# A change to a kernel

A Trainium2 kernel in Tile for eight cores. Each change is traced through the code before it is run; then its result is given, and at the end why.

## The inputs

From the reference program:

~~~python
D_MODEL = 1024
BATCH = 1
SEQ = 512
DEPTH = 2
HEAD_DIM = 64
ROPE_THETA = 10000.0
NORM_EPS = 1e-6
NEG_INF = -1e30
Q_BLOCK = 128
A_HEADS = 8
A_TOPK_MAX = 256
IDX_HEADS = 8
IDX_DIM = HEAD_DIM
B_HEADS = 4
B_VDIM = 2 * HEAD_DIM
SUBLN_EPS = 1e-5
C_HEADS = D_MODEL // HEAD_DIM
C_PATTERNS = ((128, 1), (512, 4), (2048, 16))
D_FF = ((8 * D_MODEL // 3 + 127) // 128) * 128
PLE_DIM = 256
N_EVEN = (DEPTH + 1) // 2
N_ODD = DEPTH // 2
EVEN_SPLITS = (
    A_HEADS * HEAD_DIM,
    HEAD_DIM,
    HEAD_DIM,
    IDX_HEADS * IDX_DIM,
    IDX_DIM,
    IDX_HEADS,
    2 * B_HEADS * HEAD_DIM,
    2 * B_HEADS * HEAD_DIM,
    B_HEADS * B_VDIM,
)
EVEN_IN = sum(EVEN_SPLITS)
EVEN_MIX_WIDTH = A_HEADS * HEAD_DIM + B_HEADS * B_VDIM
kernel_name = "hybrid_dsa_diff_dilated_macaron"
f32 = jnp.float32
_drawn_inputs = setup_float32
def setup_float32(seed: int = 0) -> dict:
    key = jax.random.key(0)
    ks = iter(jax.random.split(key, 32))
    def w(shape, fan_in):
        return jax.random.normal(next(ks), shape, f32) * (fan_in ** -0.5)
    def gain(shape):
        return 1.0 + 0.02 * jax.random.normal(next(ks), shape, f32)
    return {
        "x": jax.random.normal(next(ks), (BATCH, SEQ, D_MODEL), f32),
        "p": jax.random.normal(next(ks), (DEPTH, BATCH, SEQ, PLE_DIM), f32),
        "norm_ffn_a": gain((DEPTH, D_MODEL)),
        "ffn_a_wg": w((DEPTH, D_MODEL, D_FF), D_MODEL),
        "ffn_a_wu": w((DEPTH, D_MODEL, D_FF), D_MODEL),
        "ffn_a_wd": w((DEPTH, D_FF, D_MODEL), D_FF),
        "norm_mix": gain((DEPTH, D_MODEL)),
        "norm_ffn_b": gain((DEPTH, D_MODEL)),
        "ffn_b_wg": w((DEPTH, D_MODEL, D_FF), D_MODEL),
        "ffn_b_wu": w((DEPTH, D_MODEL, D_FF), D_MODEL),
        "ffn_b_wd": w((DEPTH, D_FF, D_MODEL), D_FF),
        "norm_ple": gain((DEPTH, D_MODEL)),
        "ple_gate": w((DEPTH, D_MODEL, D_MODEL), D_MODEL),
        "ple_proj": w((DEPTH, PLE_DIM, D_MODEL), PLE_DIM),
        "even_w_in": w((N_EVEN, D_MODEL, EVEN_IN), D_MODEL),
        "even_w_out": w((N_EVEN, EVEN_MIX_WIDTH, D_MODEL), EVEN_MIX_WIDTH),
        "diff_lambda_q1": 0.1 * jax.random.normal(next(ks), (N_EVEN, HEAD_DIM), f32),
        "diff_lambda_k1": 0.1 * jax.random.normal(next(ks), (N_EVEN, HEAD_DIM), f32),
        "diff_lambda_q2": 0.1 * jax.random.normal(next(ks), (N_EVEN, HEAD_DIM), f32),
        "diff_lambda_k2": 0.1 * jax.random.normal(next(ks), (N_EVEN, HEAD_DIM), f32),
        "diff_subln": gain((N_EVEN, B_VDIM)),
        "odd_w_in": w((N_ODD, D_MODEL, 3 * C_HEADS * HEAD_DIM), D_MODEL),
        "odd_w_out": w((N_ODD, C_HEADS * HEAD_DIM, D_MODEL), C_HEADS * HEAD_DIM),
        "final_norm": gain((D_MODEL,)),
    }
def setup_float32(seed=0):
    import zlib
    import numpy as np
    out = dict(_drawn_inputs(seed))
    spreads = {}
    factors = {'norm_ffn_a': 4.137,
     'norm_mix': 2.679,
     'norm_ffn_b': 6.581,
     'norm_ple': 64.0,
     'diff_subln': 19.969,
     'final_norm': 8.476}
    for name, (base, spread) in spreads.items():
        noise = np.random.default_rng([zlib.crc32(name.encode()), seed]).standard_normal(out[name].shape)
        drawn = base * np.exp(spread * noise) if base else spread * noise
        out[name] = __import__('jax').numpy.asarray(drawn.astype(out[name].dtype))
    for name, factor in factors.items():
        out[name] = (out[name] * factor).astype(out[name].dtype)
    return out
def setup_inputs():
    return {k: jnp.asarray(v).astype(jnp.bfloat16) for k, v in setup_float32(0).items()}
~~~

## The kernel

This version passes the check below. Parts that the changes do not touch are left out, as marked.

~~~python
import contextlib
import numpy as np
import ml_dtypes
from concourse import mybir
import concourse.bass as bass
F32 = mybir.dt.float32
F16 = mybir.dt.float16
BF16 = mybir.dt.bfloat16
ACT = mybir.ActivationFunctionType
ALU = mybir.AluOpType
AX = mybir.AxisListType
CORES = ("core_a", "core_b", "hbm")
T, D, NS, TC, G, C = 512, 1024, 2, 32, 4, 256
SK = 256
FF = 352
MW = [128, 128, 96]
NEG = -1e30
G8 = [list(range(8))]
LAMBDA_INIT = 0.8 - 0.6 * 1.0
LOADS = (
    ("fa0", 11.0, None),
    ("in0.0", 6.9, None),
# ... lines 23 to 37 left out
    def __init__(self, gen, clock, prio):
        self.gen, self.clock, self.prio = gen, clock, prio
        self.weight = self.need = self.cost = self.val = self.ret = None
        self.blocked = self.done = False
        self.waiters = []
def drive(roots, res, loads, fill):
# ... lines 44 to 53 left out
    def start(t):
        return t.clock if t.cost is None else max(t.clock, free.get(t.cost[0], 0.0))
    def rank(t):
        bulk = t.cost is not None and t.cost[2] == 0.0
        return start(t), bulk, bulk and t is not last, t.prio, t.clock
    while tasks:
# ... lines 60 to 69 left out
        if t.need is not None:
            k, n, waited = t.need
            res[k] -= n
            t.clock = max(t.clock, freed[k]) if waited else t.clock
            t.need = None
        elif t.cost is not None:
# ... lines 76 to 97 left out
        elif k == "join":
# ... lines 99 to 101 left out
            else:
                n.waiters.append(t)
                t.blocked = True
        elif k == "get":
# ... lines 106 to 117 left out
def input_shard_spec():
    return {
        "ffn_a_wg": (None, None, CORES),
        "ffn_a_wu": (None, None, CORES),
        "ffn_a_wd": (None, CORES, None),
        "ffn_b_wg": (None, None, CORES),
        "ffn_b_wu": (None, None, CORES),
        "ffn_b_wd": (None, CORES, None),
    }
# ... lines 127 to 131 left out
    cc = np.concatenate([c, c], 1).reshape(NS, 8, TC, 64)
    ss = np.concatenate([-s, s], 1).reshape(NS, 8, TC, 64)
    rope = np.zeros((8, 4, TC, NS, 2, 64), np.float32)
# ... lines 135 to 145 left out
    def put(col, m, s, keys):
        blk = m[s * SK : (s + 1) * SK][:, keys].reshape(SK, -1, 8, 2, TC // 2).transpose(0, 1, 3, 2, 4).reshape(8, TC, -1)
        hi = blk.astype(bf)
        lo = np.where(blk > NEG / 2, blk - hi.astype(np.float64), 0.0).astype(bf)
        mk[:, 0:TC, col : col + blk.shape[2]] = hi
        mk[:, TC : 2 * TC, col : col + blk.shape[2]] = lo
# ... lines 152 to 167 left out
    c16 = dp.reshape(128, 64).astype(np.float16)
    c32 = np.concatenate([ii, np.eye(128)], 1).astype(np.float32)
    return rope.reshape(8 * 128, NS * 128), mk.reshape(8 * 128, 5 * SK), cb, c16, c32
def kernel(tc, ins, outs):
    nc = tc.nc
    pe, act, dve, pool_e, sp = nc.tensor, nc.scalar, nc.vector, nc.gpsimd, nc.sync
# ... lines 174 to 179 left out
    SYNC_DEP = mybir.DependencyInfo(mybir.DependencyClass.Sync, mybir.DependencyReason.DATA)
    with contextlib.ExitStack() as es:
        cst = es.enter_context(tc.sbuf_pool(name="cst", bufs=1))
        wts = es.enter_context(tc.sbuf_pool(name="wts", bufs=1))
        ap_ = es.enter_context(tc.sbuf_pool(name="actp", bufs=1))
        att = es.enter_context(tc.sbuf_pool(name="att", bufs=1))
# ... lines 186 to 188 left out
        drm = es.enter_context(tc.tile_pool(name="drm", bufs=1, space=bass.MemoryType.DRAM))
        def ps(dt=F32, name="ps"):
            return psp.tile([128, 512 if dt == F32 else 1024], dt, name=name, tag="b")
        mark = [cst.tile([1, 1], F32, name=f"mark{s}") for s in range(NS)]
# ... lines 193 to 195 left out
        h = [cst.tile([128, C], F32, name=f"h{s}") for s in range(NS)]
        xin = [cst.tile([128, C], BF16, name=f"xin{s}") for s in range(NS)]
        prow = cst.tile([TC, 2, NS, 256], BF16, name="prow")
        warm = cst.tile([128, 1], F32, name="warm")
# ... lines 200 to 203 left out
        rope = cst.tile([128, NS, 2, 64], F32, name="rope")
        act.activation(warm[:], warm[:], ACT.Exp)
        c32 = cst.tile([128, 512], F32, name="c32")
        sp.dma_start(out=c32[:, 0:256], in_=d_c32[:, :])
        gall = cst.tile([64, 128], BF16, name="gall")
        GN = ("norm_ffn_a", "norm_mix", "norm_ffn_b", "norm_ple")
        def load_gain(i):
            sp.dma_start(out=gall[i * 16 : i * 16 + 16, :], in_=ins[GN[i]][:, :].rearrange("l (k p) -> (l k) p", p=128))
# ... lines 212 to 215 left out
        c16 = cst.tile([128, 320], F16, name="c16")
        II32, ID32, II32m, ON32 = c32[:, 0:128], c32[:, 128:256], c32[:, 256:384], c32[:, 384:512]
        ID16, HALF16, DP16, c16f = c16[:, 0:128], c16[:, 128:256], c16[:, 256:320], c16[:, 0:256]
# ... lines 219 to 222 left out
        mhalf = cst.tile([128, 1], F32, name="mhalf")
# ... lines 224 to 226 left out
        def wdma(out, in_):
            d = sp.dma_start(out=out, in_=in_)
            if len(flight) >= depth[0]:
                tc.add_manual_dep(d.ins, flight[-depth[0]].ins.name, SYNC_DEP, reason="bounded loads in flight")
            flight.append(d)
        def load_ffn(which, layer):
            wg = wts.tile([128, 8, FF], BF16, name="wg", tag="wg", bufs=2)
            wu = wts.tile([128, 8, FF], BF16, name="wu", tag="wu", bufs=2)
            wd = wts.tile([128, 3, D], BF16, name="wd", tag="wd", bufs=2)
# ... lines 236 to 251 left out
        def load_mat(src, k, n, tag="w16", by_row=False):
            sr = src.rearrange("(k p) f -> p k f", p=128)
            cuts = [(c, min(1024, n - c)) for c in range(0, n, 1024)]
            chunks = [wts.tile([128, k, m], BF16, name=tag, tag=tag, bufs=4 if tag == "w16" else 1) for _, m in cuts]
            order = [(x, i) for i in range(k) for x in range(len(cuts))] if by_row else [(x, i) for x in range(len(cuts)) for i in range(k)]
            for x, i in order:
                c, m = cuts[x]
                wdma(chunks[x][:, i, :], sr[:, i, c : c + m])
            return chunks
        W = {}
# ... lines 262 to 267 left out
        mk = cst.tile([128, 5 * SK], BF16, name="mk")
        wdma(mk[:], d_mk[bass.ds(pid * 128, 128), :])
        cb = cst.tile([128, 512], BF16, name="cb")
        wdma(cb[:], d_cb[:, :])
        MKL, SELb, IDb = cb[:, 0:128], cb[:, 128:384].rearrange("p (c n) -> p c n", c=2), cb[:, 384:512]
        gfin = cst.tile([128, C], BF16, name="gfin")
        lqk = cst.tile([128, 4, 64], BF16, name="lqk")
        for i, n in enumerate(("diff_lambda_q1", "diff_lambda_k1", "diff_lambda_q2", "diff_lambda_k2")):
            wdma(lqk[:, i, :], ins[n][0].partition_broadcast(128))
        subl = cst.tile([128, 1], BF16, name="subl")
# ... lines 278 to 280 left out
        for L in range(2):
# ... lines 282 to 295 left out
        g16 = cst.tile([64, 128], F32, name="g16")
        gTa = cst.tile([128, 8, 2, G], F32, name="gTa")
        def gains():
            yield "D", 0.15, 0.1
            dve.tensor_copy(g16[:], gall[:])
            yield GET
            yield "P", 0.15, 0.15
            ptg = ps(name="ptg")
            pe.transpose(ptg[:, 0:64], g16[:], ID32[0:64, 0:64])
            yield "D", 0.25, 0.1
            dve.tensor_copy(gTa[:], ptg[:, 0:64].rearrange("p (i q j) -> p i j q", q=G, j=2))
            dve.tensor_scalar(gTa[:, 6:8], gTa[:, 6:8], 0.5, None, op0=ALU.mult)
            yield PUT
        gT = {(n, l): gTa[:, i * 2 + l] for i, n in enumerate(GN) for l in range(2)}
        selb = []
        for s in range(NS):
            t_ = att.tile([128, (s + 1) * 128], BF16, name=f"selb{s}")
            pool_e.memset(t_[:], 0.0)
            selb.append(t_)
        coef = cst.tile([128, 1], F32, name="coef")
        dpc = cst.tile([128, 64], F16, name="dpc")
        dve.memset(coef[:], 1.0)
        subs = cst.tile([128, 1], F32, name="subs")
        GET = ("get", "psum", 1)
        PUT = ("put", "psum", 1)
        ORDER_DEP = mybir.DependencyInfo(mybir.DependencyClass.NoSync, mybir.DependencyReason.DATA)
        turn = []
        def in_turn(*insts):
            for i in insts:
                if turn:
                    tc.add_manual_dep(i.ins, turn[-1].ins.name, ORDER_DEP, reason="issue order on Pool")
                turn.append(i)
        def open_behind(s, ap):
            m = pool_e.tensor_copy(mark[s][:], ap)
            in_turn(m)
            tc.hold_ready_signals(G8, m.ins, stream=f"s{s}")
        pend = [None] * NS
        def landed(s, po):
            def upd():
                yield "D", 0.35, 0.1
                dve.tensor_copy(h[s][:], po)
            pend[s] = (po, (yield "fork", upd(), -0.5))
        vlast = [None] * NS
        Dn = [ap_.tile([128, 128], F16, name=f"Dn{s}") for s in range(NS)]
        def rstd(s, opens=False, over=None):
            yield "A", 0.4, 0.2
            junk = ap_.tile([128, C], BF16, name="junk", bufs=2)
            ss = sm.tile([128, 1], F32, name=f"ss{s}")
# ... lines 344 to 351 left out
            if over is not None:
                yield "D", 0.08, 0.1
                rv = sm.tile([128, 1], F32, name=f"rv{s}", bufs=1)
# ... lines 355 to 360 left out
            v = sm.tile([128, 1], F32, name=f"v{s}")
            if over is None:
                dve.tensor_scalar(v[:], pm[:, 0:1], 1e-6, None, op0=ALU.add)
                vlast[s] = v
            else:
                dve.tensor_scalar(v[:], pm[:, 0:1], 1e-6, rv[:], op0=ALU.add, op1=ALU.mult)
            yield PUT
            yield "G", 0.55, 0.1
            r = sm.tile([128, 1], F32, name=f"r{s}")
            in_turn(pool_e.tensor_tensor(out=r[:], in0=v[:], in1=mhalf[:], op=ALU.pow))
            return r
        def norm_T(s, g, opens=True):
            h16 = ap_.tile([128, C], F16, name=f"h16_{s}")
            def half(after):
                if after is not None:
                    yield "join", after[1]
                yield "G", 0.45, 0.1
                in_turn(pool_e.tensor_copy(h16[:], h[s][:]))
            hf_ = yield "fork", half(pend[s])
            r = yield from rstd(s, opens)
            yield "A", 0.29, 0.1
            act.activation(Dn[s][:], ID16, ACT.Copy, scale=r[:])
            yield "join", hf_
            return (yield from turned(s, h16, g))
        def norm_own(s, g, opens=True):
            yield "A", 0.3, 0.1
            h16 = ap_.tile([128, C], F16, name=f"h16_{s}")
            act.copy(h16[:], pend[s][0])
            rt = yield "fork", rstd(s, opens, vlast[s])
            return (yield from turned(s, h16, g)), rt
        def turned(s, h16, g):
# ... lines 392 to 394 left out
            for j in range(2):
                pe.matmul(pt[:, j * 128 : j * 128 + 128], lhsT=h16[:, j * 128 : j * 128 + 128], rhs=Dn[s][:], start=True, stop=True)
            yield "D", 0.35, 0.1
            hT = ap_.tile([128, 2, 128], F16, name=f"hT{s}")
            dve.tensor_tensor(
                out=hT[:].rearrange("p j (q t) -> p (j q) t", q=G),
                in0=pt[:, 0:256].rearrange("p (a t) -> p a t", t=TC),
                in1=g.rearrange("p j q -> p (j q)").unsqueeze(2).broadcast_to([128, 8, TC]),
                op=ALU.mult,
            )
            yield PUT
            return hT
        def kt_own(hT, k):
            q, j = k // 2, k % 2
            return hT[:, j, q * TC : (q + 1) * TC]
        def own_mm(po, hT, w, cols, nk=8):
            width = max(n for rngs in cols for _, n, _ in rngs)
            for k in range(nk):
                if k % 2 == 0:
                    yield "P", width / 512 * 0.53, 0.0, 32
                own_k(po, hT, w, cols, k, nk)
        def own_k(po, hT, w, cols, k, nk=8):
            if True:
                for cg, rngs in enumerate(cols):
                    for x, (o, n, off) in enumerate(rngs):
                        first = x == 0
                        while n > 0:
                            m = min(n, 1024 - o % 1024)
                            pe.matmul(po[cg * TC : (cg + 1) * TC, off : off + m], lhsT=kt_own(hT, k), rhs=w[o // 1024][:, k, o % 1024 : o % 1024 + m], start=(k == 0 and first), stop=(k == nk - 1), skip_group_check=(m < n or not first or len(rngs) > 1))
                            o, n, off, first = o + m, n - m, off + m, False
        def ffn(s, wname, g):
            wg, wu, wd = W[wname]
            hT = yield from norm_T(s, g, wname != "fa0")
            al = ap_.tile([128, 8, 2, 128], F16, name=f"al{s}", tag=f"ex{s}")
            with tc.collective(replica_groups=G8, shared_outs=[al[:]], sems=1, stream=f"s{s}") as cc:
                inc = cc.remote_dma_broadcast_einops(al[:], hT[:], remote_sem=cc.sems[0], repeat="R p j c -> S p R j c")
                in_turn(*cc.triggers)
                cc.wait_inc(cc.sems[0], inc, acquire=[al[:]])
            yield "X", 1.46, 1.8
            hf = ap_.tile([128, 3, SK], F16, name=f"hf{s}")
            def post(m, gu):
                yield "A", 0.3, 0.15
                n = MW[m]
                th = ap_.tile([128, 256], F32, name="th", bufs=2)
                act.activation(th[0:n], gu[0:n, 0:256], ACT.Tanh, scale=0.5)
                if m == 0:
                    yield "G", 0.2, 0.0
                    open_behind(s, th[0:1, 0:1])
                yield "D", 0.35, 0.1
                sl = ap_.tile([128, 256], F32, name="sl", bufs=2)
                dve.scalar_tensor_tensor(out=sl[0:n], in0=th[0:n], scalar=1.0, in1=gu[0:n, 0:256], op0=ALU.add, op1=ALU.mult)
                yield "D", 0.35, 0.1
                dve.scalar_tensor_tensor(out=hf[0:n, m, :], in0=sl[0:n], scalar=0.5, in1=gu[0:n, 256:512], op0=ALU.mult, op1=ALU.mult)
                yield PUT
            yield "weight", wname
            yield "get", "burst", 1
            posts = []
            for m in range(3):
# ... lines 453 to 455 left out
                for x in range(2):
                    w = (wg, wu)[x]
                    for k in range(8):
                        if k % 4 == 0:
                            yield "P", 0.54, 0.0
                        q, j = k // 2, k % 2
                        pe.matmul(gu[0:n, x * 256 : x * 256 + 256], lhsT=w[:, k, m * 128 : m * 128 + n], rhs=al[:, :, j, q * TC : (q + 1) * TC], start=(k == 0), stop=(k == 7))
                posts.append((yield "fork", post(m, gu)))
            yield "put", "burst", 1
            rso = ap_.tile([128, 8, C], F16, name=f"rso{s}")
            def evac(S2, pd, e):
                yield "AD"[e], 0.3, 0.1
                (act.copy, dve.tensor_copy)[e](rso[:, S2, :], pd)
                return None
            def down(pd, i, S, ms):
                for m in ms:
                    for q in range(G):
                        pe.matmul(pd[q * TC : (q + 1) * TC, i * C : (i + 1) * C], lhsT=hf[0 : MW[m], m, S * TC : (S + 1) * TC], rhs=wd[0 : MW[m], m, q * C : (q + 1) * C], start=(m == 0), stop=(m == 2))
            def last(e1, e2):
                yield "join", e1
                yield "join", e2
                yield PUT
# ... lines 478 to 486 left out
            for s2 in range(4):
# ... lines 488 to 493 left out
                for i in range(2):
                    S = s2 * 2 + i
                    yield "P", 0.13 if s2 < 2 and i == 0 else 0.4, 0.01, 32
                    down(pd, i, S, (2,) if s2 < 2 and i == 0 else range(3))
                    ev.append((yield "fork", evac(S, pd[:, i * C : (i + 1) * C], i)))
                evs.append((yield "fork", last(*ev)))
            yield "used", wname
            for e in evs:
                yield "join", e
            rsi = ap_.tile([128, 8, C], F16, name=f"rsi{s}", tag=f"ex{s}")
            with tc.collective(replica_groups=G8, shared_outs=[rsi[:]], sems=1, stream=f"s{s}") as cc:
                inc = cc.remote_dma_broadcast_einops(rsi[:], rso[:], remote_sem=cc.sems[0], rearrange="R p S f -> S p R f")
                in_turn(*cc.triggers)
                cc.wait_inc(cc.sems[0], inc, acquire=[rsi[:]])
            yield GET
            pr = ps(name="pr")
            yield "P", 0.53, 0.01
            pe.matmul(pr[:, 0:C], lhsT=ID32, rhs=h[s][:], start=True, stop=False)
            yield "X", 1.46, 1.5
            yield "P", 1.05, 0.15
            for r in range(8):
                pe.matmul(pr[:, 0:C], lhsT=HALF16, rhs=rsi[:, r, :], start=False, stop=(r == 7))
            yield from landed(s, pr[:, 0:C])
        def rope_tile(xv, n0, n1, nh, outs_, s, r):
            yield "D", 2.1 * nh / 8, 0.1
            a = ap_.tile([128, nh, 64], F32, name=f"ra{nh}", tag=f"ra{nh}")
            b = ap_.tile([128, nh, 64], F32, name=f"rb{nh}")
            P = n1 - n0
            dve.scalar_tensor_tensor(out=a[n0:n1], in0=xv, scalar=r[n0:n1], in1=rope[n0:n1, s, 0, :].unsqueeze(1).broadcast_to([P, nh, 64]), op0=ALU.mult, op1=ALU.mult)
            for x in range(2):
                d0, s0 = x * 32, (1 - x) * 32
                dve.scalar_tensor_tensor(out=b[n0:n1, :, d0 : d0 + 32], in0=xv[:, :, s0 : s0 + 32], scalar=r[n0:n1], in1=rope[n0:n1, s, 1, d0 : d0 + 32].unsqueeze(1).broadcast_to([P, nh, 32]), op0=ALU.mult, op1=ALU.mult)
            for o in outs_:
                dve.tensor_tensor(out=o, in0=a[n0:n1], in1=b[n0:n1], op=ALU.add)
        def rope_k(x, out, s):
            yield "G", 1.3, 0.1
            a = ap_.tile([128, 2, 64], F32, name=f"ka{s}")
            b = ap_.tile([128, 2, 64], F32, name=f"kb{s}")
            P = slice(32, 64)
            in_turn(pool_e.tensor_tensor(out=a[P], in0=x[P], in1=rope[P, s, 0, :].unsqueeze(1).broadcast_to([32, 2, 64]), op=ALU.mult))
            for h0 in range(2):
                d0, s0 = h0 * 32, (1 - h0) * 32
                in_turn(pool_e.tensor_tensor(out=b[P, :, d0 : d0 + 32], in0=x[P, :, s0 : s0 + 32], in1=rope[P, s, 1, d0 : d0 + 32].unsqueeze(1).broadcast_to([32, 2, 32]), op=ALU.mult))
            for d in range(2):
                in_turn(pool_e.tensor_tensor(out=out[P, :, d, :], in0=a[P], in1=b[P], op=ALU.add))
        def tr4(x16):
            yield GET
            yield "P", 0.3, 0.15
            pt = ps(F16, name="ptq")
            for hp in range(4):
                pe.transpose(pt[:, hp * 128 : hp * 128 + 128], x16[:, hp * 128 : hp * 128 + 128], ID16)
            return pt[:, 0:512].rearrange("p (a c t) -> p a c t", a=4, c=G)
        def scores(s, q_of, i, K, slot_of, mask=None):
            yield "P", 0.3 * (s + 1), 0.15, 32
            S = ps(name="S")
            for s2 in range(s + 1):
                ms = mask(s2) if mask else []
                for n, (l, r, lo, hi) in enumerate(ms):
                    pe.matmul(S[:, s2 * SK + lo : s2 * SK + hi], lhsT=l, rhs=r, start=(n == 0), stop=False, skip_group_check=True)
                for x in range(4):
                    hp, e = i * 2 + x // 2, (x % 2) * 64
                    pe.matmul(S[x * TC : (x + 1) * TC, s2 * SK : (s2 + 1) * SK], lhsT=q_of(hp)[e : e + 64], rhs=K[s2][e : e + 64, :, slot_of(hp), :].rearrange("p r (k t) -> p k r t", k=2), start=not ms, stop=True, skip_group_check=bool(ms))
            return S
        def head(s, q_of, i, K, slot_of, mask, n, eng, pv):
# ... lines 558 to 561 left out
            S = yield from scores(s, q_of, i, K, slot_of, mask)
            yield "D", 0.33 * (s + 1), 0.1
            nm = sm.tile([128, 1], F32, name=f"nm{s}", bufs=4)
            dve.tensor_reduce(out=nm[:], in_=S[:, 0:nk], axis=AX.X, op=ALU.max, negate=True)
            yield "A", 0.2 + 0.2 * (s + 1), 0.15
            P = ap_.tile([128, nk], F16, name=f"P{s}", bufs=3)
            sum_ = sm.tile([128, 1], F32, name=f"sum{s}", bufs=4)
# ... lines 569 to 571 left out
            ri = sm.tile([128, 1], F32, name=f"ri{s}", bufs=4)
            dve.reciprocal(ri[:], sum_[:])
            yield "A", 0.26, 0.1
            Dm = ap_.tile([128, n], F16, name=f"D{n}", bufs=4)
            act.activation(Dm[:], ID16 if n == 128 else dpc[:], ACT.Copy, scale=ri[:])
            yield GET
            yield "P", 0.08 * nkt, 0.15
            pt = ps(name="ptp")
            for kt in range(nkt):
                pe.matmul(pt[:, kt * n : kt * n + n], lhsT=P[:, kt * 128 : kt * 128 + 128], rhs=Dm[:], start=True, stop=True)
            PT = ap_.tile([128, nkt * n], F16, name=f"PT{n}{s}", bufs=2)
            e = i % 2 if eng is None else eng
            yield "AD"[e], 0.2 + nkt * n / 512 * 0.4, 0.1
            (act.copy, dve.tensor_copy)[e](PT[:], pt[:, 0 : nkt * n])
            yield PUT
            yield "P", 0.08 * nkt, 0.1
            pv(i, PT)
            yield "put", f"h{s}", 1
        def out_proj(s, mT, w):
            yield GET
            yield "P", 0.53, 0.01
            po = ps(name="po")
            pe.matmul(po[:, 0:C], lhsT=ID32, rhs=h[s][:], start=True, stop=False, skip_group_check=True)
            yield "P", 1.05, 0.15, 32
            for k in range(8):
                for q in range(G):
                    pe.matmul(po[q * TC : (q + 1) * TC, 0:C], lhsT=mT[:, k, :], rhs=w[0][:, k, q * C : (q + 1) * C], start=False, stop=(k == 7), skip_group_check=True)
            yield from landed(s, po[:, 0:C])
        Kt = {0: [None, None], 1: [None, None]}
        Vt = {0: [None, None], 1: [None, None]}
        def transfer(busy, lat):
            yield "X", busy, lat
        def kv_gather(s, L, Ks, nslot, Vparts):
            K = att.tile([128, 8, nslot, TC], F16, name=f"K{L}{s}", tag=f"K{s}")
            Vs = [att.tile([128, 2, n], F16, name=f"V{L}{s}{i}", tag=f"V{s}{i}") for i, (_, n) in enumerate(Vparts)]
            with tc.collective(replica_groups=G8, shared_outs=[K[:]] + [v[:] for v in Vs], sems=1 + len(Vs), stream=f"s{s}") as cc:
                i0 = cc.remote_dma_broadcast_einops(K[:], Ks[:], remote_sem=cc.sems[0], repeat="R p s c -> S p R s c")
                iv = [cc.remote_dma_broadcast_einops(Vs[i][:], src, remote_sem=cc.sems[1 + i], repeat="R (k p) c -> S (R p) k c", sizes={"k": 2}) for i, (src, _) in enumerate(Vparts)]
                in_turn(*cc.triggers)
                cc.wait_inc(cc.sems[0], i0, acquire=[K[:]])
                for i, x in enumerate(iv):
                    cc.wait_inc(cc.sems[1 + i], x, acquire=[Vs[i][:]])
            Kt[L][s], Vt[L][s] = K, Vs
        def topk(s, Sc):
            yield "A", 0.35, 0.1
            nc_ = (s + 1) * SK // 2
            isc = ap_.tile([64, nc_], F32, name=f"isc{s}")
            act.copy(isc[:, 0:nc_], Sc[0:64, 0:nc_])
            yield PUT
            Lst = ap_.tile([64, 128], F32, name=f"Lst{s}")
            wk = ap_.tile([64, nc_], F32, name=f"wk{s}")
            for r in range(16):
                yield "D", 0.2 + 0.13 * s, 0.15
                cur = isc if r == 0 else wk
                dve.max(out=Lst[:, r * 8 : r * 8 + 8], in_=cur[:, 0:nc_])
                if r < 15:
                    yield "D", 0.2 + 0.13 * s, 0.15
# ... lines 629 to 631 left out
            ptl = ps(name="ptl")
            pe.transpose(ptl[:, 0:64], Lst[:], ID32[0:64, 0:64])
            yield "A", 0.25, 0.15
            LT = ap_.tile([128, 2, 2, 32], F32, name=f"LT{s}")
            act.copy(LT[:], ptl[:, 0:64].rearrange("p (c q) -> p c q", c=2).unsqueeze(2).broadcast_to([128, 2, 2, 32]))
            yield PUT
            yield GET
            yield "P", 0.2, 0.15
            pab = ps(name="pab")
            for c in range(2):
                pe.transpose(pab[0:64, c * 128 : c * 128 + 128], LT[:, c].rearrange("p a b -> p (a b)"), ID32)
            yield "A", 0.3, 0.15
            AB = ap_.tile([64, 2, 128], F32, name=f"AB{s}")
            act.copy(AB[:].rearrange("p a b -> p (a b)"), pab[0:64, 0:256])
            yield PUT
            yield "D", 1.2, 0.1
            mn = ap_.tile([64, 129], F32, name=f"mn{s}")
            dve.tensor_tensor(out=mn[:, 0:127], in0=AB[:, 0, 0:127], in1=AB[:, 1, 126::-1], op=ALU.min)
            dve.tensor_copy(mn[:, 127:129], AB[:, :, 127])
            thr = sm.tile([64, 1], F32, name=f"thr{s}", bufs=1)
            dve.tensor_reduce(out=thr[:], in_=mn[:], axis=AX.X, op=ALU.max)
            dve.tensor_scalar(thr[:], thr[:], -1e29, None, op0=ALU.max)
            dve.tensor_scalar(selb[s][0:64, :], isc[:, 0:nc_], thr[:], NEG, op0=ALU.is_lt, op1=ALU.mult)
        def mixer0(s):
            nk = (s + 1) * SK
            nkt = 2 * (s + 1)
            nc_ = nk // 2
            w = W["in0"]
            hT, rt = yield from norm_own(s, gT["norm_mix", 0])
            P1COLS = [[(0, 512, 0)], [(640, 512, 0)], [(1224, 512, 0)], [(1736, 512, 0)]]
            P2COLS = [[(2248, 512, 0)], [(512, 128, 0), (1152, 64, 128)], [], []]
            yield "get", "burst", 1
            yield "get", "psum", 3
            p1, p2, p4 = ps(name="p1"), ps(name="p2"), ps(name="p4")
            if s == 0:
                for k in range(8):
                    yield "weight", f"in0.{k}"
                    yield "P", 0.53, 0.01, 32
                    own_k(p2, hT, w, P2COLS, k)
                    own_k(p1, hT, w, P1COLS, k)
            else:
                yield "weight", "in0"
                yield from own_mm(p2, hT, w, P2COLS)
            def side():
                r = yield "join", rt
                kk16 = ap_.tile([128, 2, 2, 64], F16, name=f"kk16{s}")
                yield "A", 0.2, 0.1
                xk = ap_.tile([128, 2, 64], F32, name=f"xk{s}")
                act.activation(xk[32:64], p2[32:64, 0:256].rearrange("p (a b) -> p a b", a=2)[:, :, 0:64], ACT.Copy, scale=r[32:64])
                rk = yield "fork", rope_k(xk, kk16, s), -0.5
                yield "A", 0.8, 0.1
                V16 = ap_.tile([64, 512], F16, name=f"V16{s}")
                act.activation(V16[0:32, :], p2[0:32, :], ACT.Copy, scale=r[0:32])
                act.activation(V16[32:64, 0:128].rearrange("p (a b) -> p a b", a=2), p2[32:64, 64:128].unsqueeze(1).broadcast_to([32, 2, 64]), ACT.Copy, scale=r[32:64])
                yield PUT
                yield "join", rk
                yield GET
                yield "P", 0.15, 0.15
                ptk = ps(F16, name="ptk")
                for i in range(2):
                    pe.transpose(ptk[:, i * TC : (i + 1) * TC], kk16[32:64, i].rearrange("p a b -> p (a b)"), c16[32:64, 32:64])
                yield "A", 0.2, 0.1
                Ks = ap_.tile([128, 6, TC], F16, name=f"Ks{s}")
                act.copy(Ks[:, 4:6, :].rearrange("p a b -> p (a b)"), ptk[:, 0 : 2 * TC])
                yield PUT
                return Ks, V16
            sd = yield "fork", side()
            if s > 0:
                yield from own_mm(p1, hT, w, P1COLS)
            yield "P", 0.2, 0.1, 32
            for k in range(8):
                for g_ in range(4):
                    pe.matmul(p4[g_ * TC : (g_ + 1) * TC, 0:2], lhsT=kt_own(hT, k), rhs=w[1][:, k, 192 + g_ : 200 : 4], start=(k == 0), stop=(k == 7))
            yield "used", "in0"
            yield "put", "burst", 1
            x1 = ap_.tile([128, 512], F16, name=f"x16{s}")
            r = yield "join", rt
            yield from rope_tile(p1[:].rearrange("p (a b) -> p a b", a=8), 0, 128, 8, [x1[:].rearrange("p (a b) -> p a b", a=8)], s, r)
            yield PUT
            t1 = yield from tr4(x1)
            Ks, V16 = yield "join", sd
            yield "A", 0.3, 0.1
            act.copy(Ks[:, 0:4, :], t1[:, :, 3, :])
            kv_gather(s, 0, Ks, 6, [(V16[0:32, :], 512), (V16[32:64, 0:128], 128)])
            kx = yield "fork", transfer(2.0, 1.0)
            yield "A", 0.45, 0.1
            qT = att.tile([128, 3, 4, TC], F16, name=f"qT{s}", tag=f"qT{s}")
            act.copy(qT[:], t1[:, :, 0:3, :].rearrange("p a c t -> p c a t"))
            yield PUT
            wi = sm.tile([128, 2], F32, name=f"wi{s}", bufs=1)
            dve.tensor_scalar(wi[:], p4[:, 0:2], r[:], None, op0=ALU.mult)
            yield PUT
            yield "join", kx
            K, V = Kt[0], Vt[0]
            wII = ap_.tile([128, 2, 32], F16, name=f"wII{s}")
            yield "D", 0.25, 0.1
            for i in range(2):
                dve.tensor_scalar(wII[:, i, :], II32[:, 0:32], wi[:, i : i + 1], None, op0=ALU.mult)
            rls = []
            for i in range(2):
                yield GET
                S = yield from scores(s, lambda hp: qT[:, 1, hp, :], i, K, lambda hp: 5)
                yield "A", 0.2 + 0.2 * (s + 1), 0.15
                rl = ap_.tile([128, nk], F16, name=f"rl{s}{i}")
                act.activation(rl[:], S[:, 0:nk], ACT.Relu)
                yield PUT
                rls.append(rl)
            yield GET
            yield "P", 0.35 * (s + 1), 0.15
            sc = ps(name="sc")
            for c in range(2):
                o = sc[c * 32 : c * 32 + 32, 0:nc_]
                masked = s == 0 or c == 1
                for i in range(2):
                    pe.matmul(o, lhsT=wII[:, i, :], rhs=rls[i][:, c * nc_ : (c + 1) * nc_], start=(i == 0), stop=(i == 1 and not masked))
                if masked:
                    mo = c * nc_ if s == 0 else SK
                    pe.matmul(o, lhsT=MKL[:, 0:32], rhs=mk[:, mo : mo + nc_], start=False, stop=True)
            tk = yield "fork", topk(s, sc), -0.5
            mT = att.tile([128, 8, TC], F16, name=f"mT{s}")
            def heads_b():
                yield GET
                OB = ps(name="OB")
                def pv(i, PT):
                    for hp2 in range(2):
                        hp = i * 2 + hp2
                        for kt in range(nkt):
                            pe.matmul(OB[:, hp * TC : (hp + 1) * TC], lhsT=V[kt // 2][0][:, kt % 2, hp * 128 : hp * 128 + 128], rhs=PT[:, kt * 64 + hp2 * TC : kt * 64 + (hp2 + 1) * TC], start=(kt == 0), stop=(kt == nkt - 1))
                def b_mask(s2):
                    return [(MKL, mk[:, s * SK : (s + 1) * SK], 0, SK)] if s2 == s else []
                hs = []
                for i in range(2):
                    hs.append((yield "fork", head(s, lambda hp: qT[:, 2, hp, :], i, K, lambda hp: hp, b_mask, 64, 0, pv)))
                for x in hs:
                    yield "join", x
                yield "A", 0.25, 0.15
                sq = ap_.tile([128, 128], F32, name=f"sq{s}")
# ... lines 769 to 774 left out
                v2 = sm.tile([128, 1], F32, name=f"v2{s}", bufs=1)
# ... lines 776 to 778 left out
                r2 = sm.tile([128, 1], F32, name=f"r2{s}", bufs=1)
                in_turn(pool_e.tensor_tensor(out=r2[:], in0=v2[:], in1=mhalf[:], op=ALU.pow))
                yield "D", 0.2, 0.1
                dg = ap_.tile([128, 128], F32, name=f"dg{s}")
                dve.tensor_scalar(dg[:], ID32, r2[:], None, op0=ALU.mult)
                yield GET
                yield "P", 0.25, 0.15
                pv2 = ps(name="pv2")
                pe.matmul(pv2[:, 0:128], lhsT=ON32, rhs=dg[:], start=True, stop=True)
                yield "A", 0.25, 0.15
                vv_ = ap_.tile([128, 128], F32, name=f"vv2{s}")
                act.activation(vv_[:], pv2[:, 0:128], ACT.Copy, scale=128.0)
                yield PUT
                yield "D", 0.25, 0.1
                dve.scalar_tensor_tensor(out=mT[:, 4:8, :].rearrange("p a b -> p (a b)"), in0=OB[:, 0:128], scalar=subs[:], in1=vv_[:], op0=ALU.mult, op1=ALU.mult)
                yield PUT
            hb = yield "fork", heads_b()
            yield "join", tk
            yield GET
            OA = ps(name="OA")
            def a_mask(s2):
                if s == 0:
                    return [(SELb[:, 0, :], selb[s][:], 0, 128), (SELb[:, 1, :], selb[s][:], 128, 256)]
                return [(SELb[:, s2, :], selb[s][:], 0, SK)]
            def pva(i, PT):
                for kt in range(nkt):
                    pe.matmul(OA[:, i * 128 : i * 128 + 128], lhsT=V[kt // 2][1][:, kt % 2, :], rhs=PT[:, kt * 128 : kt * 128 + 128], start=(kt == 0), stop=(kt == nkt - 1))
            hs = []
            for i in range(2):
                hs.append((yield "fork", head(s, lambda hp: qT[:, 0, hp, :], i, K, lambda hp: 4, a_mask, 128, None, pva)))
            for x in hs:
                yield "join", x
            yield "A", 0.3, 0.1
            oav = OA[:, 0:256].rearrange("p (a b) -> p a b", a=4)
            for e in range(2):
                (dve.tensor_copy, act.copy)[e](mT[e * 64 : e * 64 + 64, 0:4, :], oav[e * 64 : e * 64 + 64, :, e * TC : (e + 1) * TC])
            yield PUT
            yield "join", hb
# ... lines 817 to 819 left out
        def mixer1(s):
            nkt = 2 * (s + 1)
            w = W["in1"]
            hT, rt = yield from norm_own(s, gT["norm_mix", 1])
            yield "weight", "in1"
            yield "get", "burst", 1
            yield "get", "psum", 2
            p1, p2 = ps(name="p1"), ps(name="p2")
            yield from own_mm(p1, hT, w, [[(0, 512, 0)], [(1024, 512, 0)], [(512, 512, 0)], [(1536, 512, 0)]])
            x1 = ap_.tile([128, 512], F16, name=f"x16{s}")
            V16 = ap_.tile([64, 512], F16, name=f"V16{s}")
            def vside():
                yield from own_mm(p2, hT, w, [[(2048, 512, 0)], [(2560, 512, 0)], [], []])
                yield "used", "in1"
                yield "put", "burst", 1
                r = yield "join", rt
                yield "A", 0.6, 0.1
                act.activation(V16[:], p2[0:64, :], ACT.Copy, scale=r[0:64])
                yield PUT
            vs = yield "fork", vside()
            r = yield "join", rt
            yield from rope_tile(p1[:].rearrange("p (a b) -> p a b", a=8), 0, 128, 8, [x1[:].rearrange("p (a b) -> p a b", a=8)], s, r)
            yield PUT
            t1 = yield from tr4(x1)
            yield "A", 0.3, 0.1
            Ks = ap_.tile([128, 8, TC], F16, name=f"Ksb{s}")
            for x in range(2):
                (act.copy, dve.tensor_copy)[x](Ks[:, x * 4 : x * 4 + 4, :], t1[:, :, 1 + 2 * x, :])
            yield "join", vs
            kv_gather(s, 1, Ks, 8, [(V16[0:32, :], 512), (V16[32:64, :], 512)])
            kx = yield "fork", transfer(2.9, 0.4)
            yield "A", 0.3, 0.1
            qT = att.tile([128, 2, 4, TC], F16, name=f"qTb{s}", tag=f"qT{s}")
            act.copy(qT[:], t1[:, :, 0:4:2, :].rearrange("p a c t -> p c a t"))
            yield PUT
            yield "join", kx
            K, V = Kt[1], Vt[1]
            def mask(s2):
                o = 2 * SK if s == 0 else 3 * SK + s2 * SK
                return [(MKL, mk[:, o : o + SK], 0, SK)]
            mT = att.tile([128, 8, TC], F16, name=f"mT{s}")
            yield GET
            O = ps(name="O")
            qsel = lambda hp: qT[:, hp // 4, hp % 4, :]
            def pv(i, PT):
                for hp2 in range(2):
                    hp = i * 2 + hp2
                    for kt in range(nkt):
                        pe.matmul(O[:, hp * 64 : hp * 64 + 64], lhsT=V[kt // 2][hp // 4][:, kt % 2, (hp % 4) * 128 : (hp % 4) * 128 + 128], rhs=PT[:, kt * 128 + hp2 * 64 : kt * 128 + hp2 * 64 + 64], start=(kt == 0), stop=(kt == nkt - 1))
            hs = []
            for i in range(4):
                hs.append((yield "fork", head(s, qsel, i, K, lambda hp: hp, mask, 128, None, pv)))
            for x in hs:
                yield "join", x
            yield "A", 0.4, 0.1
            ov = O[:].rearrange("p (a b) -> p a b", a=8)
            for e in range(2):
                (dve.tensor_copy, act.copy)[e](mT[e * 64 : e * 64 + 64, :, :], ov[e * 64 : e * 64 + 64, :, e * TC : (e + 1) * TC])
            yield PUT
            yield "weight", "out1"
            yield from out_proj(s, mT, W["out1"])
            yield "used", "out1"
        def ple_pre(s, L):
# ... lines 883 to 885 left out
            for i in range(2):
                pe.transpose(pp_[:, i * TC : (i + 1) * TC], prow[:, L, s, i * 128 : i * 128 + 128], IDb[0:TC, 0:TC])
            yield "A", 0.2, 0.1
            t_ = cst.tile([128, 2, TC], BF16, name=f"pT{s}{L}")
            act.copy(t_[:].rearrange("p a b -> p (a b)"), pp_[:, 0 : 2 * TC])
            yield PUT
            yield "weight", f"pp{L}"
# ... lines 893 to 895 left out
            for k in range(2):
                for q in range(G):
                    pe.matmul(pg[q * TC : (q + 1) * TC, C : 2 * C], lhsT=t_[:, k, :], rhs=W[f"pp{L}"][0][:, k, q * C : (q + 1) * C], start=(k == 0), stop=(k == 1))
            yield "used", f"pp{L}"
            return pg
        def ple(s, L):
# ... lines 902 to 909 left out
            th = ap_.tile([128, C], F32, name="th", bufs=2)
            act.activation(th[:], pg[:, 0:C], ACT.Tanh, scale=r[:])
            yield "D", 0.8, 0.1
            t2 = ap_.tile([128, C], F32, name="sl", bufs=2)
# ... lines 914 to 916 left out
        def final(s):
            r = yield from rstd(s, True)
            yield "D", 0.4, 0.1
            y = ap_.tile([128, C], BF16, name=f"y{s}")
            dve.scalar_tensor_tensor(out=y[:], in0=h[s][:], scalar=r[:], in1=gfin[:], op0=ALU.mult, op1=ALU.mult)
            ya = att.tile([128, 8, C], BF16, name=f"ya{s}", tag=f"K{s}")
            with tc.collective(replica_groups=G8, shared_outs=[ya[:]], sems=1, stream=f"s{s}") as cc:
                inc = cc.remote_dma_broadcast_einops(ya[:], y[:], remote_sem=cc.sems[0], repeat="R p f -> S p R f")
                in_turn(*cc.triggers)
                cc.wait_inc(cc.sems[0], inc, acquire=[ya[:]])
            ov = outs[0][0, s * SK : (s + 1) * SK, :].rearrange("(r t) (q c) -> q t r c", r=8, q=G)
            for q in range(G):
                (sp, act)[q % 2 if s == NS - 1 else 0].dma_start(out=ov[q], in_=ya[q * TC : (q + 1) * TC])
        def stream(s):
            yield from ffn(s, "fa0", gT["norm_ffn_a", 0])
            yield from mixer0(s)
            yield from ffn(s, "fb0", gT["norm_ffn_b", 0])
            yield from ple(s, 0)
            yield from ffn(s, "fa1", gT["norm_ffn_a", 1])
            yield from mixer1(s)
            yield from ffn(s, "fb1", gT["norm_ffn_b", 1])
            yield from ple(s, 1)
            yield from final(s)
        def setup():
            lp = sm.tile([128, 2, 64], F32, name="lp", bufs=1)
            yield "D", 0.4, 0.1
            dve.tensor_tensor(out=lp[:], in0=lqk[:, 0:4:2, :], in1=lqk[:, 1:4:2, :], op=ALU.mult)
            ls = sm.tile([128, 2], F32, name="ls", bufs=1)
            dve.tensor_reduce(out=ls[:], in_=lp[:], axis=AX.X, op=ALU.add)
            le = sm.tile([128, 2], F32, name="le", bufs=1)
# ... lines 947 to 949 left out
            nlam = sm.tile([128, 1], F32, name="nlam", bufs=1)
# ... lines 951 to 956 left out
        dummy = psw.tile([128, 512], F32, name="dummy")
        def fill(gap, at):
            if gap > 0.6:
                for _ in range(int(gap * (0.75 if at > 16.0 else 0.35) / 0.12)):
                    pe.matmul(dummy[:, 0:256], lhsT=ID16, rhs=c16f, start=True, stop=True)
        ET = mybir.EngineType
# ... lines 963 to 965 left out
~~~

## The check

Each version is built for the chip and then run in the instruction-level simulator with its race detector on. The run must end, and the outputs must be finite and agree with the reference within bounds. A version can fail by a data race, a semaphore race, a deadlock, NaN or inf, wrong values, a read of memory that it has not written, or a refusal by the build. The simulator fills memory that was never written with NaN and refuses most reads of bytes that still belong to an earlier tile. Tile gives a tile its slot at its first write; tiles of one tag take their slots in the order in which the code first writes them, while other ready work may be reordered; a deadlock over slots is found when the kernel is built.

## Change 1, to the kernel above

~~~diff
--- before.py
+++ after.py
@@ -408,7 +408,7 @@
             q, j = k // 2, k % 2
             return hT[:, j, q * TC : (q + 1) * TC]
         def own_mm(po, hT, w, cols, nk=8):
-            width = max(n for rngs in cols for _, n, _ in rngs)
+            width = max(sum(n for _, n, _ in rngs) for rngs in cols)
             for k in range(nk):
                 if k % 2 == 0:
                     yield "P", width / 512 * 0.53, 0.0, 32
@@ -526,16 +526,15 @@
             for o in outs_:
                 dve.tensor_tensor(out=o, in0=a[n0:n1], in1=b[n0:n1], op=ALU.add)
         def rope_k(x, out, s):
-            yield "G", 1.3, 0.1
-            a = ap_.tile([128, 2, 64], F32, name=f"ka{s}")
-            b = ap_.tile([128, 2, 64], F32, name=f"kb{s}")
-            P = slice(32, 64)
-            in_turn(pool_e.tensor_tensor(out=a[P], in0=x[P], in1=rope[P, s, 0, :].unsqueeze(1).broadcast_to([32, 2, 64]), op=ALU.mult))
+            yield "G", 1.2, 0.1
+            a = ap_.tile([128, 64], F32, name=f"ka{s}")
+            b = ap_.tile([128, 64], F32, name=f"kb{s}")
+            in_turn(pool_e.tensor_tensor(out=a[:], in0=x[:], in1=rope[:, s, 0, :], op=ALU.mult))
             for h0 in range(2):
                 d0, s0 = h0 * 32, (1 - h0) * 32
-                in_turn(pool_e.tensor_tensor(out=b[P, :, d0 : d0 + 32], in0=x[P, :, s0 : s0 + 32], in1=rope[P, s, 1, d0 : d0 + 32].unsqueeze(1).broadcast_to([32, 2, 32]), op=ALU.mult))
+                in_turn(pool_e.tensor_tensor(out=b[:, d0 : d0 + 32], in0=x[:, s0 : s0 + 32], in1=rope[:, s, 1, d0 : d0 + 32], op=ALU.mult))
             for d in range(2):
-                in_turn(pool_e.tensor_tensor(out=out[P, :, d, :], in0=a[P], in1=b[P], op=ALU.add))
+                in_turn(pool_e.tensor_tensor(out=out[:, d, :], in0=a[:], in1=b[:], op=ALU.add))
         def tr4(x16):
             yield GET
             yield "P", 0.3, 0.15
@@ -603,10 +602,14 @@
             yield "X", busy, lat
         def kv_gather(s, L, Ks, nslot, Vparts):
             K = att.tile([128, 8, nslot, TC], F16, name=f"K{L}{s}", tag=f"K{s}")
-            Vs = [att.tile([128, 2, n], F16, name=f"V{L}{s}{i}", tag=f"V{s}{i}") for i, (_, n) in enumerate(Vparts)]
+            Vs = [att.tile([128, 2, n], F16, name=f"V{L}{s}{i}", tag=f"V{s}{i}") for i, (_, n, _) in enumerate(Vparts)]
             with tc.collective(replica_groups=G8, shared_outs=[K[:]] + [v[:] for v in Vs], sems=1 + len(Vs), stream=f"s{s}") as cc:
                 i0 = cc.remote_dma_broadcast_einops(K[:], Ks[:], remote_sem=cc.sems[0], repeat="R p s c -> S p R s c")
-                iv = [cc.remote_dma_broadcast_einops(Vs[i][:], src, remote_sem=cc.sems[1 + i], repeat="R (k p) c -> S (R p) k c", sizes={"k": 2}) for i, (src, _) in enumerate(Vparts)]
+                iv = []
+                for i, (src, n, g) in enumerate(Vparts):
+                    m = n // g
+                    incs = [cc.remote_dma_broadcast_einops(Vs[i][:, :, x * m : x * m + m], src(x), remote_sem=cc.sems[1 + i], repeat="R (k p) c -> S (R p) k c", sizes={"k": 2}) for x in range(g)]
+                    iv.append(sum(incs))
                 in_turn(*cc.triggers)
                 cc.wait_inc(cc.sems[0], i0, acquire=[K[:]])
                 for i, x in enumerate(iv):
@@ -659,14 +662,14 @@
             w = W["in0"]
             hT, rt = yield from norm_own(s, gT["norm_mix", 0])
             P1COLS = [[(0, 512, 0)], [(640, 512, 0)], [(1224, 512, 0)], [(1736, 512, 0)]]
-            P2COLS = [[(2248, 512, 0)], [(512, 128, 0), (1152, 64, 128)], [], []]
+            P2COLS = [[(2248, 128, 0), (576, 64, 128)], [(2376, 128, 0), (512, 64, 128)], [(2504, 128, 0), (1152, 64, 128)], [(2632, 128, 0), (1152, 64, 128)]]
             yield "get", "burst", 1
             yield "get", "psum", 3
             p1, p2, p4 = ps(name="p1"), ps(name="p2"), ps(name="p4")
             if s == 0:
                 for k in range(8):
                     yield "weight", f"in0.{k}"
-                    yield "P", 0.53, 0.01, 32
+                    yield "P", 0.39, 0.01, 32
                     own_k(p2, hT, w, P2COLS, k)
                     own_k(p1, hT, w, P1COLS, k)
             else:
@@ -674,25 +677,24 @@
                 yield from own_mm(p2, hT, w, P2COLS)
             def side():
                 r = yield "join", rt
-                kk16 = ap_.tile([128, 2, 2, 64], F16, name=f"kk16{s}")
-                yield "A", 0.2, 0.1
-                xk = ap_.tile([128, 2, 64], F32, name=f"xk{s}")
-                act.activation(xk[32:64], p2[32:64, 0:256].rearrange("p (a b) -> p a b", a=2)[:, :, 0:64], ACT.Copy, scale=r[32:64])
+                kk16 = ap_.tile([128, 2, 64], F16, name=f"kk16{s}")
+                yield "A", 0.25, 0.1
+                xk = ap_.tile([128, 64], F32, name=f"xk{s}")
+                act.activation(xk[:], p2[:, 128:192], ACT.Copy, scale=r[:])
                 rk = yield "fork", rope_k(xk, kk16, s), -0.5
-                yield "A", 0.8, 0.1
-                V16 = ap_.tile([64, 512], F16, name=f"V16{s}")
-                act.activation(V16[0:32, :], p2[0:32, :], ACT.Copy, scale=r[0:32])
-                act.activation(V16[32:64, 0:128].rearrange("p (a b) -> p a b", a=2), p2[32:64, 64:128].unsqueeze(1).broadcast_to([32, 2, 64]), ACT.Copy, scale=r[32:64])
+                yield "A", 0.5, 0.1
+                V16 = ap_.tile([128, 256], F16, name=f"V16{s}")
+                act.activation(V16[:, 0:128], p2[:, 0:128], ACT.Copy, scale=r[:])
+                act.activation(V16[0:32, 128:256].rearrange("p (a b) -> p a b", a=2), p2[0:32, 128:192].unsqueeze(1).broadcast_to([32, 2, 64]), ACT.Copy, scale=r[0:32])
                 yield PUT
                 yield "join", rk
                 yield GET
                 yield "P", 0.15, 0.15
                 ptk = ps(F16, name="ptk")
-                for i in range(2):
-                    pe.transpose(ptk[:, i * TC : (i + 1) * TC], kk16[32:64, i].rearrange("p a b -> p (a b)"), c16[32:64, 32:64])
+                pe.transpose(ptk[:, 0:128], kk16[:].rearrange("p a b -> p (a b)"), ID16)
                 yield "A", 0.2, 0.1
                 Ks = ap_.tile([128, 6, TC], F16, name=f"Ks{s}")
-                act.copy(Ks[:, 4:6, :].rearrange("p a b -> p (a b)"), ptk[:, 0 : 2 * TC])
+                act.copy(Ks[:, 4:6, :], ptk[:, 0:128].rearrange("p (a b) -> p a b", a=4)[:, 1:4:2, :])
                 yield PUT
                 return Ks, V16
             sd = yield "fork", side()
@@ -712,7 +714,7 @@
             Ks, V16 = yield "join", sd
             yield "A", 0.3, 0.1
             act.copy(Ks[:, 0:4, :], t1[:, :, 3, :])
-            kv_gather(s, 0, Ks, 6, [(V16[0:32, :], 512), (V16[32:64, 0:128], 128)])
+            kv_gather(s, 0, Ks, 6, [(lambda x: V16[x * TC : (x + 1) * TC, 0:128], 512, 4), (lambda x: V16[0:TC, 128:256], 128, 1)])
             kx = yield "fork", transfer(2.0, 1.0)
             yield "A", 0.45, 0.1
             qT = att.tile([128, 3, 4, TC], F16, name=f"qT{s}", tag=f"qT{s}")
@@ -827,14 +829,14 @@
             p1, p2 = ps(name="p1"), ps(name="p2")
             yield from own_mm(p1, hT, w, [[(0, 512, 0)], [(1024, 512, 0)], [(512, 512, 0)], [(1536, 512, 0)]])
             x1 = ap_.tile([128, 512], F16, name=f"x16{s}")
-            V16 = ap_.tile([64, 512], F16, name=f"V16{s}")
+            V16 = ap_.tile([128, 256], F16, name=f"V16{s}")
             def vside():
-                yield from own_mm(p2, hT, w, [[(2048, 512, 0)], [(2560, 512, 0)], [], []])
+                yield from own_mm(p2, hT, w, [[(2048 + g_ * 256, 256, 0)] for g_ in range(G)])
                 yield "used", "in1"
                 yield "put", "burst", 1
                 r = yield "join", rt
-                yield "A", 0.6, 0.1
-                act.activation(V16[:], p2[0:64, :], ACT.Copy, scale=r[0:64])
+                yield "A", 0.35, 0.1
+                act.activation(V16[:], p2[:, 0:256], ACT.Copy, scale=r[:])
                 yield PUT
             vs = yield "fork", vside()
             r = yield "join", rt
@@ -846,7 +848,7 @@
             for x in range(2):
                 (act.copy, dve.tensor_copy)[x](Ks[:, x * 4 : x * 4 + 4, :], t1[:, :, 1 + 2 * x, :])
             yield "join", vs
-            kv_gather(s, 1, Ks, 8, [(V16[0:32, :], 512), (V16[32:64, :], 512)])
+            kv_gather(s, 1, Ks, 8, [(lambda x: V16[x * TC : (x + 1) * TC, :], 512, 2), (lambda x: V16[(x + 2) * TC : (x + 3) * TC, :], 512, 2)])
             kx = yield "fork", transfer(2.9, 0.4)
             yield "A", 0.3, 0.1
             qT = att.tile([128, 2, 4, TC], F16, name=f"qTb{s}", tag=f"qT{s}")
~~~

### Trace

1. The hunks, in order.
 - `own_mm`: `width` becomes the largest sum over a group's ranges; it feeds only the cost in `yield "P"`.
 - `rope_k`: `ka{s}`/`kb{s}` shrink to [128, 64]; the five Pool ops run on all 128 partitions.
 - `kv_gather`: `Vparts` entries become (function, n, g); `g` broadcasts per V tile, all on `cc.sems[1 + i]`, their increments summed.
 - `mixer0`: `P2COLS` spreads over four column groups of bank `p2`; a cost drops to 0.39.
 - `side`: `kk16`, `xk`, `V16` are reshaped; one full transpose into `ptk`; `Ks[:, 4:6]` comes from a strided view.
 - `mixer0` call of `kv_gather`: four pieces for V0, one for V1.
 - `mixer1`: `V16` is [128, 256]; `p2` has 256 columns in each of four groups; the call is split 2 + 2.

2. `width`. For `P2COLS` it is 128 + 64 = 192; for mixer1's `p2`, 256. `P1COLS` stays 512. The old mixer1 list had empty groups; none is left. Costs steer only the order in which generators emit; the `GET`, `PUT`, burst and fork counts stay as they were in both mixers. In `drive` the ordering is partly left out, but tasks still join on the same partners.

3. `P2COLS` against the weight layout. Running sums of `EVEN_SPLITS`: A q 0, A k 512, A v 576, index q 640, index k 1152, index weight 1216, B q 1224, B k 1736, B v 2248, end 2760. Group 0 takes 2248..2375 and 576..639 (A v). Group 1 takes 2376..2503 and 512..575 (A k). Groups 2 and 3 take 2504..2631 and 2632..2759, each with 1152..1215 (index k). Chunks are 1024 wide: 2248 is `w[2]` column 200, and the last piece, 2632, is columns 584..711 of a 712-wide chunk. No range crosses a 1024 boundary, so the inner `while` runs once per range.

4. Does the second range of each group accumulate onto stale data? At k = 0 for group 0: x = 0 has `start=True` into `po[0:32, 0:128]`, then x = 1 has `start=False` into `po[0:32, 128:192]`. The Trainium skill's PSUM page states that a first matmul clears the bits over the whole 2 KiB bank in the quadrants it writes, and that a matmul without the flag overwrites where the bit is clear. Columns 128..191 of quadrant 0 are clear then, so k = 0 overwrites. At k = 3 both ranges add; at k = 7 both carry `stop`. Group 1's `start` clears only quadrant 1, so group 0's sums survive. `skip_group_check` is true because `len(rngs) > 1`. MATMULs complete in program order, so the order inside the quadrant holds.

5. Is `p2` fully written before it is read? Reads are `p2[:, 128:192]`, `p2[:, 0:128]` and `p2[0:32, 128:192]`. All four groups write columns 0..191, group 2 included through its extra copy of index k. Nothing in `p2[:, 192:]` is read. `scale=r[:]` takes 128 partitions of `r`, which the Pool `pow` writes whole. Row q*32 + t of `p2` is token t; `rope_tile` on `p1` already applies `r[n0:n1]` over rows 0..127 for the same tokens, so the factor of each row matches.

6. Pool rope. `x[:]` [128, 64], `rope[:, s, 0, :]` [128, 64], `a` [128, 64]: equal. For h0 = 0, `b[:, 0:32]` takes `x[:, 32:64]`; for h0 = 1, `b[:, 32:64]` takes `x[:, 0:32]`. Both halves of `b` are written before the adds. `out[:, d, :]` fills both halves of `kk16`. All operands are in SBUF, legal for GpSimd; each element stays on its partition, so no Q7 core reads another's share.

7. Could the rope rows differ between groups? The table has a dimension of 4, and its filling lines are left out, so a query scale may sit in some groups. A k is still roped on rows 32..63, group 1, exactly as before. Index k moves from group 1 to group 3. In mixer1 groups 1 and 3 both carry keys (columns 1024 and 1536), a layout that fits equal key rows there. A positive scale on index k would in any case only scale the scores: relu, weighted sum and the choice against a threshold keep their order, and the mask at -1e30 and the floor -1e29 remain far outside. The suspicion does not change the selection. Group 0's roped A v is never used as a key.

8. The transpose. `kk16` viewed as [128, 128] gives `ptk[:, 0:128]`, F16 in and out, with column 32g + t. The view `a=4` indexed `1:4:2` picks g = 1 and g = 3: `Ks[:, 4]` is A k and `Ks[:, 5]` is index k, each duplicated over partitions 0..63 and 64..127. The readers use slot 4 for A heads and slot 5 for the indexer, so the slots agree. All of `kk16` is written, so the transpose meets no NaN.

9. `V16` in mixer0. `V16[:, 0:128]` holds B v piece g on rows 32g..32g+31. `V16[0:32, 128:256]` holds A v twice, from group 0. Rows 32..127 of columns 128..255 stay unwritten; the sources read are `V16[x*32:(x+1)*32, 0:128]` for x = 0..3 and `V16[0:32, 128:256]`, none of which touches them. The tile is 512 B a partition instead of 1024, under the same name and shape in both mixers.

10. `kv_gather` in mixer0. For i = 0: m = 128, and x = 0, 1, 2, 3 write `Vs[0][:, :, 0:128]`, `128:256`, `256:384`, `384:512`; source [32, 128] with k = 2 gives p = 16, and 8 × 16 = 128 rows. The four slices tile 512 columns. For i = 1: m = 128, one slice. The B heads read `hp * 128 : hp * 128 + 128`, so piece x is head x's value: correct. Mixer1: m = 256; i = 0 takes rows 0 and 32 (groups 0, 1: columns 2048..2559), i = 1 rows 64 and 96 (2560..3071). `pv` reads `(hp % 4) * 128` of `V[..][hp // 4]`: correct. The top of `w[2]` is 3072 - 2048 = 1024.

11. Can one wait be met by a part of the increments? `iv` holds `sum(incs)`, and the wait on `cc.sems[1 + i]` asks for all four pieces' total. Each piece contributes its own share once, so a total short of any piece cannot satisfy it, and nothing else in the block uses that semaphore. `sum` needs numbers; the left operand 0 fits a count. `cc.triggers` is still splatted after all broadcasts have been made. The `acquire` names the whole `Vs[i]`, covering every slice. Whether the builder limits broadcasts per semaphore is not printed.

12. Does `vside` finish before the gather? `yield "join", vs` stands before `kv_gather`, and `act.activation(V16[:], p2[:, 0:256], ...)` is traced inside `vside`; in mixer0 the `join` on `sd` does the same. The lambdas are called inside `kv_gather` at once, so they see the right `V16`.

13. Weighing. No fault followed from the trace. The riskiest new access is the group of sliced broadcasts sharing one semaphore; `iv.append(sum(incs))`, with the wait on the total, closes it. The remaining doubt is builder behaviour not printed and shifts in emission order. The forecast is a pass.

Verdict before the run: it passes the check (chance of passing: 87 in 100).

### Result

The version passed the check.

## Why change 1 passed

A near version read memory that it had not written, or went out of bounds:

~~~text
concourse.bass_interp.WorkerFailure: Worker process crashed during simulation: 1 (exit code 1), 2 (exit code 1), 3 (exit code 1), 4 (exit code 1), 5 (exit code 1), 6 (exit code 1), 7 (exit code 1), 8 (exit code 1)
Worker 1 raised RuntimeError: Attempt to read data for psum tensor p2_679 (id: 23) accessed memory that's potentially conflicting with
- gu_469 (line 191, id: 12)
~~~

From that version to this one:

~~~diff
--- before.py
+++ after.py
@@ -663,5 +663,5 @@
             hT, rt = yield from norm_own(s, gT["norm_mix", 0])
             P1COLS = [[(0, 512, 0)], [(640, 512, 0)], [(1224, 512, 0)], [(1736, 512, 0)]]
-            P2COLS = [[(2248, 128, 0), (576, 64, 128)], [(2376, 128, 0), (512, 64, 128)], [(2504, 128, 0)], [(2632, 128, 0), (1152, 64, 128)]]
+            P2COLS = [[(2248, 128, 0), (576, 64, 128)], [(2376, 128, 0), (512, 64, 128)], [(2504, 128, 0), (1152, 64, 128)], [(2632, 128, 0), (1152, 64, 128)]]
             yield "get", "burst", 1
             yield "get", "psum", 3
~~~

The change is easiest to break at `act.activation(xk[:], p2[:, 128:192], ACT.Copy, scale=r[:])`, which now reads columns 128 to 191 of all four column groups of bank `p2`. Group 2 needs no key there: `Ks[:, 4:6, :]` takes only groups 1 and 3 from `ptk` through `[:, 1:4:2, :]`. It still has to be written, and `(1152, 64, 128)` in the third list of `P2COLS` does that by computing index k a second time.

The near version's third list held only `(2504, 128, 0)`. Rows 64 to 95 of columns 128 to 191 were then never written by the new tile, and the simulator refused a read of `p2_679` as conflicting with `gu_469`, an earlier tile. The message names no columns or instruction, but the added range is the only difference, and the `xk` read is the only one that takes those bytes: the other reads are `p2[:, 0:128]` and `p2[0:32, 128:192]`. The rule that decides it is the check's: the simulator refuses most reads of bytes that still belong to an earlier tile, and this engine read is one of them.

The range is second in its group and starts with `start=False`. The PSUM page's rule makes that sound: the first range's `start` clears the quadrant's bits across the bank, so the k = 0 product overwrites. The V pushes hold too: each wait on `cc.sems[1 + i]` asks for `sum(incs)`.

The trace in hindsight. The forecast was right. Step 5 decided it: it noted that all four groups write columns 0 to 191, "group 2 included through its extra copy of index k", which is exactly the range the near version lacked. Step 4 supplied why that range does not add to old data.

Step 2 says too much with "Costs steer only the order in which generators emit": `fill` also emits dummy matmuls by the length of a gap. They write only `dummy`, so nothing followed from it. Step 7 rested on the left-out filling of the rope table and argued from mixer1's layout; its scaling argument covers a positive factor only. Step 11 left open whether several broadcasts may share one semaphore, and took `inc` to be a number that `sum` can add; the pass shows that the builder accepts both here. The run on a chip is not run.

To carry over. When an engine read of a PSUM tile is widened to all partitions, check that every column group's matmuls write every column read, including groups whose result is later discarded.
